# A change to a kernel

A Trainium2 kernel in raw Bass for eight cores. Each change is traced through the code before it is run; then its result is given, and at the end why.

## The inputs

From the reference program:

~~~python
D_MODEL = 1024
BATCH = 8
SEQ = 8192
DEPTH = 2
GRID_W = 64
CTX_LEN = 256
N_MIXERS = 2
EXPAND = 2
D_INNER = EXPAND * D_MODEL
CONV_WIDTH = 31
HEAD_DIM = 128
N_Q_HEADS = D_INNER // HEAD_DIM
N_KV_HEADS = N_Q_HEADS // 4
GROUP = N_Q_HEADS // N_KV_HEADS
KV_DIM = N_KV_HEADS * HEAD_DIM
ROPE_AXIS_DIM = HEAD_DIM // 2
ROPE_THETA = 10000.0
Q_BLOCK = 128
RMS_EPS = 1e-6
LN_EPS = 1e-5
kernel_name = "hybrid_conformer_gqa_prefix_dit"
def setup_inputs(seed: int = 0) -> dict:
    key = jax.random.key(seed)
    ks = jax.random.split(key, 32)
    f32 = jnp.float32
    D, E = D_MODEL, D_INNER
    def nrm(k, shape, scale):
        return jax.random.normal(k, shape, f32) * scale
    return {
        "x": nrm(ks[0], (BATCH, SEQ, D), 1.0),
        "c": nrm(ks[1], (BATCH, D), 1.0),
        "ctx": nrm(ks[2], (BATCH, CTX_LEN, D), 1.0),
        "c_ctx": nrm(ks[3], (D,), 1.0),
        "l0_norm_g": 1.0 + nrm(ks[4], (D,), 0.02),
        "l0_ada_w": nrm(ks[5], (D, 3 * D), D ** -0.5),
        "l0_ada_b": nrm(ks[6], (3 * D,), 0.01),
        "l0_w_in": nrm(ks[7], (D, 3 * E), D ** -0.5),
        "l0_b_in": nrm(ks[8], (3 * E,), 0.01),
        "l0_dw_w": nrm(ks[9], (CONV_WIDTH, E), CONV_WIDTH ** -0.5),
        "l0_dw_b": nrm(ks[10], (E,), 0.01),
        "l0_ln_g": 1.0 + nrm(ks[11], (E,), 0.02),
        "l0_ln_b": nrm(ks[12], (E,), 0.01),
        "l0_w_out": nrm(ks[13], (E, D), E ** -0.5),
        "l0_b_out": nrm(ks[14], (D,), 0.01),
        "l1_norm_g": 1.0 + nrm(ks[15], (D,), 0.02),
        "l1_ada_w": nrm(ks[16], (D, 3 * D), D ** -0.5),
        "l1_ada_b": nrm(ks[17], (3 * D,), 0.01),
        "l1_w_in": nrm(ks[18], (D, 2 * E + 2 * KV_DIM), D ** -0.5),
        "l1_q_norm_g": 1.0 + nrm(ks[19], (HEAD_DIM,), 0.02),
        "l1_k_norm_g": 1.0 + nrm(ks[20], (HEAD_DIM,), 0.02),
        "l1_w_out": nrm(ks[21], (E, D), E ** -0.5),
        "final_norm_g": 1.0 + nrm(ks[22], (D,), 0.02),
    }
~~~

## The kernel

This version passes the check below. Parts that the changes do not touch are left out, as marked.

~~~python
import contextlib
import numpy as np
import concourse.bass as bass
import concourse.mybir as mybir
from concourse.bass_utils import run_bass_kernel_spmd
F32 = mybir.dt.float32
BF16 = mybir.dt.bfloat16
ALU = mybir.AluOpType
AF = mybir.ActivationFunctionType
AX = mybir.AxisListType
D = 1024
E = 2048
NK = 8
NCH = 16
CW = 31
HALO = 15
WIN = 96
CTX = 256
NQH = 16
NKV = 4
KVD = 512
W1C = 2 * E + 2 * KVD
# ... lines 23 to 28 left out
class Buf:
    __slots__ = ("name", "last_write", "reads", "parts", "prev")
    def __init__(self, name=""):
        self.name = name
        self.last_write = None
        self.reads = {}
        self.parts = {}
        self.prev = {}
# ... lines 37 to 44 left out
class FW:
    def __init__(self, nc, stack):
        self.nc = nc
        self.sems = {}
        self.E = {}
        for e in ENGS:
            self.sems[f"tl_{e}"] = stack.enter_context(nc.semaphore(f"tl_{e}"))
            self.E[e] = EngState(e)
            for i in range(N_DMA_SEMS[e]):
                k = f"dq_{e}_{i}"
                self.sems[k] = stack.enter_context(nc.semaphore(k))
                self.E[e].dma_sems.append([k, 0])
    def _collect(self, eng, reads, writes, after=()):
# ... lines 58 to 108 left out
    def op(self, eng, name, kw, reads=(), writes=(), signal=True, args=(), also=None, first=False):
        fn = (lambda e, name=name, args=args, kw=kw: getattr(e, name)(*args, **kw))
        st = self.E[eng]
        waits = self._collect(eng, reads, writes, self._part(also, first, ()))
        if signal:
            st.n += 1
            ev = (f"tl_{eng}", st.n)
        else:
            assert eng == "tensor"
            ev = (f"tl_{eng}", st.n + 1)
        st.queue.append((waits, fn, (f"tl_{eng}", 1) if signal else None))
        self._post(ev, reads, writes)
        if also is not None:
            also.parts[ev[0]] = max(also.parts.get(ev[0], 0), ev[1])
        return ev
    def dma(self, eng, out, in_, reads=(), writes=(), after=(), also=None, first=False, **kw):
        st = self.E[eng]
        slot = st.dma_sems[st.dma_rr % len(st.dma_sems)]
        st.dma_rr += 1
        k = slot[0]
        waits = self._collect(eng, reads, writes, self._part(also if not writes else None, first, after.items() if after else ()))
        if slot[1] > 0 and st.seen.get(k, 0) < slot[1]:
            st.seen[k] = slot[1]
            waits.append((k, slot[1]))
        slot[1] += 16
        ev = (k, slot[1])
        st.queue.append((waits, (lambda e, o=out, i=in_, kw=kw: e.dma_start(out=o, in_=i, **kw)), (k, 16)))
        self._post(ev, reads, writes)
        if also is not None and not writes:
            also.parts[ev[0]] = max(also.parts.get(ev[0], 0), ev[1])
        return ev
# ... lines 140 to 179 left out
class Pool:
    def __init__(self, nc, stack, name, shape, dtype, n, psum=False):
        self.items = []
        for i in range(n):
            mk = nc.psum_tensor if psum else nc.sbuf_tensor
            t = stack.enter_context(mk(f"pl_{name}{i}", shape, dtype))
            self.items.append((t, Buf(f"{name}{i}")))
        self.i = 0
    def get(self):
        it = self.items[self.i % len(self.items)]
        self.i += 1
        return it
class Ring:
    def __init__(self, items):
        self.items = items
        self.i = 0
    def get(self):
        it = self.items[self.i % len(self.items)]
        self.i += 1
        return it
def build_program(L=SEQ):
    assert L % 512 == 0
    NKEY = CTX + L
    NKC = NKEY // 128
    nc = bass.Bass("TRN2", target_bir_lowering=False)
    def din(name, shape):
        return nc.dram_tensor(name, list(shape), F32, kind="ExternalInput").ap()
    x_d = din("x", [L, D]); c_d = din("c", [D]); ctx_d = din("ctx", [CTX, D]); cctx_d = din("c_ctx", [D])
    l0_norm_g = din("l0_norm_g", [D]); l0_ada_w = din("l0_ada_w", [D, 3 * D]); l0_ada_b = din("l0_ada_b", [3 * D])
    l0_w_in = din("l0_w_in", [D, 3 * E]); l0_b_in = din("l0_b_in", [3 * E]); l0_dw_w = din("l0_dw_w", [CW, E])
    l0_dw_b = din("l0_dw_b", [E]); l0_ln_g = din("l0_ln_g", [E]); l0_ln_b = din("l0_ln_b", [E])
    l0_w_out = din("l0_w_out", [E, D]); l0_b_out = din("l0_b_out", [D])
    l1_norm_g = din("l1_norm_g", [D]); l1_ada_w = din("l1_ada_w", [D, 3 * D]); l1_ada_b = din("l1_ada_b", [3 * D])
    l1_w_in = din("l1_w_in", [D, W1C]); l1_q_norm_g = din("l1_q_norm_g", [128]); l1_k_norm_g = din("l1_k_norm_g", [128])
    l1_w_out = din("l1_w_out", [E, D]); final_norm_g = din("final_norm_g", [D])
    ident_d = din("ident", [128, 128]); cos_d = din("rope_cos", [L, 64]); sin_d = din("rope_sin", [L, 64])
# ... lines 216 to 222 stand in the diff
    hT_d = dscr("hT0", [(CTX + L) // 128, 128, NK * 128], BF16)
    vC_d = dscr("vC", [NBCK * WIN + 32, E], BF16)
    vL_d = dscr("vL", [NBLK * WIN + 32, E], BF16)
    coC_d = dscr("coC", [NBCK * WIN, E], F32)
    coL_d = dscr("coL", [NBLK * WIN, E], F32)
    w1in_bf = dscr("w1in_bf", [128, NK, W1C], BF16)
    w1out_bf = dscr("w1out_bf", [128, NCH, D], BF16)
    modrow = dscr("modrow", [2, 2, 3 * D], F32)
    gbrow = dscr("gbrow", [2, D], F32)
    x1_d = dscr("x1", [L, D], F32)
    ctx1_d = dscr("ctx1", [CTX, D], F32)
    qT_d = dscr("qT", [NQH, 128, L], BF16)
    kT_d = dscr("kT", [NKV, 128, NKEY], BF16)
    V_d = dscr("V", [NKV, 128, NKC, 128], BF16)
    szT_d = dscr("szT", [NQH, 128, L], BF16)
    with contextlib.ExitStack() as top:
        fw = FW(nc, top)
        def T(stack, name, shape, dt):
            return stack.enter_context(nc.sbuf_tensor("sb_" + name, list(shape), dt))
        ident = T(top, "ident", [128, 128], F32); identb = T(top, "identb", [128, 128], BF16)
        onesb = T(top, "onesb", [128, 128], BF16)
        binc = T(top, "binc", [128, 3 * NCH], F32);
        mod1 = T(top, "mod1", [128, 2, 16], F32)
        mhalf = T(top, "mhalf", [128, 32], F32)
        Bc = Buf("consts")
        PSALL = top.enter_context(nc.psum_tensor("psall", [128, 4096], F32))
        PSW = [PSALL[:, i * 1024:(i + 1) * 1024] for i in range(4)]
        PS = [PSALL[:, i * 512:(i + 1) * 512] for i in range(8)]
        PB = [Buf(f"ps{i}") for i in range(8)]
        NTC = CTX // 128
        NTL = L // 128
        NBC = -(-CTX // WIN)
# ... lines 255 to 264 stand in the diff
            ebig = T(ph, "ebig", [CW, WIN + 128], BF16); Beb = Buf()
            hq_p = Pool(nc, ph, "hq", [128, NK, 128], BF16, 4)
            t1_p = Pool(nc, ph, "t1", [128, 512], F32, 2)
            th_p = Pool(nc, ph, "th", [128, 512], F32, 2)
            ta_p = Pool(nc, ph, "ta", [128, 512], F32, 2)
            vst_p = Pool(nc, ph, "vst0", [128, 512], BF16, 4)
            vsb_p = Pool(nc, ph, "vsb", [128, NBA, 128], BF16, 2)
            tz_p = Pool(nc, ph, "toep", [128, 128, WIN], BF16, 1)
            co_p = Pool(nc, ph, "cost", [128, NBA, 128], F32, 1)
# ... lines 274 to 282 stand in the diff
            gate_p = Pool(nc, ph, "gatef", [128, D], F32, 1)
            GA = [((PS[0], Buf()), (PS[1], Buf())), ((PS[2], Buf()), (PS[3], Buf()))]
            CV = [(PS[4], Buf()), (PS[5], Buf())]
            TG = [(PS[6], Buf()), (PS[7], Buf())]
            Bmr = [Buf(), Buf()]
# ... lines 288 to 293 stand in the diff
                xt, Bxt = xt_p.get()
                fw.dma("sync", xt[:, :], (x_d if kind else ctx_d)[i * 128:(i + 1) * 128, :], writes=[Bxt])
                return xt, Bxt
            def load_wq(q):
                wq, Bwq = wqs[q % 2], Bwqs[q % 2]
# ... lines 299 to 304 stand in the diff
            def f32v(t):
                return t[:, :, :].rearrange("p a b -> p (a b)").bitcast(F32) if t.dtype == BF16 else t[:, :, :].rearrange("p a b -> p (a b)")
            ada_in = ((l0_ada_w, l0_ada_b), (l1_ada_w, l1_ada_b))
            def ada_load(l, n, buf):
                t, Bt = buf
                v = f32v(t)[:, 0:4096].rearrange("p (k n) -> p k n", k=NK)
                fw.dma("sync", v, ada_in[l][0].rearrange("(p k) n -> p k n", k=NK)[:, :, n * 512:(n + 1) * 512], writes=[Bt])
                return v, Bt
            def ada_rows(l, n, ld, bank):
# ... lines 314 to 317 left out
                fw.dma("sync", ab[:, :], ada_in[l][1][n * 512:(n + 1) * 512].partition_broadcast(2), writes=[Bab])
                for k in range(NK):
                    fw.op("tensor", "matmul", dict(out=ps_[0:2, 0:512], lhsT=condT[:, :, k], rhs=v[:, k, :], start=(k == 0), stop=(k == NK - 1)),
                          reads=[Bt, Bcond], writes=[Bps], signal=(k == NK - 1))
# ... lines 322 to 353 left out
            def background():
# ... lines 355 to 363 left out
                fw.dma("sync", gate[0][:, :], modrow[0, 0, 2 * D:3 * D].partition_broadcast(128), reads=[Bmr[0]], writes=[gate[1]])
                ld = ada_load(1, 0, vsb_p.items[0])
                yield
                for n in range(6):
                    nld = ada_load(1, n + 1, vsb_p.items[(n + 1) % 2]) if n < 5 else None
                    yield
                    ada_rows(1, n, ld, CV[n % 2])
                    ld = nld
                    yield
                for i in range(4):
                    yield from fold(l0_w_out, w0out_bf[0], i, "vector", gate)
                gate = gate_p.get()
                fw.dma("sync", gate[0][:, :], modrow[0, 1, 2 * D:3 * D].partition_broadcast(128), reads=[Bmr[0]], writes=[gate[1]])
                for i in range(4):
                    yield from fold(l0_w_out, w0out_bf[1], i, "gpsimd", gate)
                ada_cols()
                fw.dma("sync", gate[0][:, :], modrow[1, 0, 2 * D:3 * D].partition_broadcast(128), reads=[Bmr[1]], writes=[gate[1]])
                yield
# ... lines 382 to 390 stand in the diff
            fw.dma("sync", craw[:, 0, :], c_d.rearrange("(p k) -> p k", k=NK), writes=[Bcond])
            fw.dma("sync", craw[:, 1, :], cctx_d.rearrange("(p k) -> p k", k=NK), writes=[], also=Bcond)
            abufs = [tz_p.items[0], vsb_p.items[0], vsb_p.items[1], co_p.items[0]]
# ... lines 394 to 396 left out
            fw.dma("sync", ident[:], ident_d, writes=[Bc])
            load_wq(0)
            fw.op("scalar", "activation", dict(out=condT[:], in_=craw[:], func=AF.Silu), reads=[Bcond], writes=[Bcond])
            fw.op("vector", "tensor_copy", dict(out=identb[:], in_=ident[:]), reads=[Bc], writes=[Bc])
            fw.op("vector", "memset", dict(ap=onesb[:], constant=1.0), writes=[Bc])
            fw.op("vector", "memset", dict(ap=mhalf[:, :], constant=-0.5), writes=[Bc])
# ... lines 403 to 407 left out
            fw.op("vector", "tensor_copy", dict(out=ebig[:, WIN:WIN + CW], in_=ident[0:CW, 0:CW]), reads=[Bc], writes=[Beb])
# ... lines 409 to 434 left out
            def front_b(ti):
                xt, Bxt, ss, Bss = xs[ti]
                xb, Bxb = xb_p.get()
# ... lines 438 to 442 left out
            def front_c(ti):
                xb, Bxb = xs.pop(ti)
                ho, Bho = hq_p.get()
# ... lines 446 to 453 left out
            def load_h(ti):
                h, Bh = hq_p.get()
                fw.dma("scalar", h[:].rearrange("p k t -> p (k t)"), hT_d[ti], reads=[Bht[ti]], writes=[Bh])
                return h, Bh
            def conv_steps(q, after):
                def load_v(cg):
                    v, Bv = vsb_p.items[0]
                    c0 = cg * 128
# ... lines 462 to 513 left out
            def glu_tail(p):
                th, Bth, ta, Bta, q, ti = p
# ... lines 516 to 524 left out
            bsteps = None
            bg = background()
            cst = casts()
            for q in range(4):
# ... lines 529 to 541 left out
                for ti in range(len(tiles)):
                    if q == 0:
                        if ti + 4 < len(tiles):
                            xs[ti + 4] = load_x(ti + 4)
                        if ti + 2 < len(tiles):
                            front_r(ti + 2)
                        next(bg, None)
                        if ti == len(tiles) - 2:
                            load_wq(1)
# ... lines 551 to 558 stand in the diff
                    (pg, Bpg), (pa, Bpa) = GA[ti % 2]
                    for (ps_, Bps, off) in ((pg, Bpg, 512), (pa, Bpa, 0)):
                        while q > 0 and acc >= 0.0:
                            step = next(bsteps, None)
# ... lines 563 to 565 left out
                        if q == 0 and off == 0 and ti + 1 < len(tiles):
                            hs[ti + 1] = front_c(ti + 1)
                        acc += PER_SLOT
                        for k in range(NK):
                            fw.op("tensor", "matmul", dict(out=ps_[:, :], lhsT=h[:, k, :], rhs=wqs[q % 2][:, k, off:off + 512], start=(k == 0), stop=(k == NK - 1)),
                                  reads=[Bh, Bwqs[q % 2][k // 2]], writes=[Bps], signal=(k == NK - 1))
# ... lines 572 to 576 left out
                    if q == 0 and ti + 2 < len(tiles):
                        front_b(ti + 2)
                    fw.op("vector", "tensor_tensor", dict(out=ta[:, :], in0=pa[:, :], in1=bag[:, 0:512], op=ALU.add), reads=[Bpa, Bbag], writes=[Bta])
                    tail = (th, Bth, ta, Bta, q, ti)
                    if q == 0 and ti + 3 < len(tiles):
                        front_a(ti + 3)
                glu_tail(tail)
                for g in (bg,) if q == 0 else (bsteps, cst) if q == 2 else (bsteps,):
                    for _ in g:
                        pass
                if q == 0:
                    Bco = co_p.items[0][1]
                    for b in Bch:
# ... lines 590 to 605 stand in the diff
            sl_p = Pool(nc, ph, "sl", [128, E], BF16, 2)
            sz_p = [(T(ph, f"szc{i}", [128, NCH, 512], BF16), [Buf() for _ in range(NCH)]) for i in range(2)]
            wg_p = Pool(nc, ph, "wgt", [128, NCH, 128], BF16, 2)
            xr_p = Pool(nc, ph, "xrc", [128, D], F32, 5)
            ZP = [(PS[0], Buf()), (PS[1], Buf())]
            TP = [(PS[2], Buf()), (PS[3], Buf())]
            OP = [(PS[4], Buf()), (PS[5], Buf())]
            XT = [(PS[6], Buf()), (PS[7], Buf())]
# ... lines 614 to 622 stand in the diff
            def set_gate(ci):
                fw.dma("sync", w0out[:], w0out_bf[ci], writes=[Bw0out])
                fw.dma("sync", gbo[:], gbrow[ci].partition_broadcast(128), writes=[Bg])
            blocks = [(0, 0, NTC)] + [(1, b * 4, 4) for b in range(NTL // 4)]
            def load_hz(bi):
                kind, j0, n = blocks[bi]
                hz, Bhz = hz_p.get()
                g0 = (NTC if kind else 0) + j0
                fw.dma("sync", hz[:, 0:n, :, :].rearrange("p j k t -> p j (k t)"), hT_d[g0:g0 + n].rearrange("j p f -> p j f"), writes=[Bhz])
                return hz, Bhz, n
            zc = [0]
            def z_step(c, hzs, szs):
                hz, Bhz, n = hzs
                sz, Bsz = szs
# ... lines 637 to 647 stand in the diff
                co, Bco = co_p.get(); xr, Bxr = xr_p.get()
                fw.dma("sync", co[:, :], (coL_d if kind else coC_d)[r0:r0 + 128, :], writes=[Bco])
                fw.dma("sync", xr[:, :], (x_d if kind else ctx_d)[r0:r0 + 128, :], writes=[Bxr])
                return dict(co=co, Bco=Bco, xr=xr, Bxr=Bxr, bi=bi, j=j, kind=kind, r0=r0)
            def ln_a(t):
# ... lines 653 to 658 left out
                fw.op("gpsimd", "tensor_tensor", dict(out=mv[:, 3:4], in0=mv[:, 2:3], in1=mhalf[:, 0:1], op=ALU.pow), reads=[Bmv, Bc], writes=[Bmv])
# ... lines 660 to 669 left out
            def tr(t, szs):
                sl, Bsl, j = t["sl"], t["Bsl"], t["j"]
                sz, Bsz = szs
# ... lines 673 to 703 left out
            def h_pre(t):
# ... lines 705 to 708 left out
                fw.op("gpsimd", "tensor_tensor", dict(out=ss[:, :], in0=ss[:, :], in1=mhalf[:, 0:1], op=ALU.pow), reads=[Bss, Bc], writes=[Bss])
                fw.op("vector", "tensor_scalar", dict(out=xn[:, :], in0=xr[:, :], scalar1=ss[:, 0:1], scalar2=None, op0=ALU.mult), reads=[Bxr, Bss], writes=[Bxn])
                t["xn"] = (xn, Bxn)
            def h_tr(t):
                xn, Bxn = t["xn"]
                ho, Bho = ho_p.get()
                ci = 1 - t["kind"]
                for half in range(2):
                    pt, Bpt = XT[half]
                    for kk in range(4):
                        k = half * 4 + kk
                        fw.op("tensor", "transpose", dict(out=pt[:, kk * 128:(kk + 1) * 128], in_=xn[:, k * 128:(k + 1) * 128], identity=ident[:, :]),
                              reads=[Bxn, Bc], writes=[Bpt], signal=(kk == 3))
                    for kk in range(4):
                        k = half * 4 + kk
# ... lines 724 to 742 stand in the diff
                    bi, j = seq[i]
# ... lines 744 to 760 stand in the diff
                    o_step(T_[i - 1])
                    if i < N and T_[i - 1]["kind"] != T_[i]["kind"]:
                        set_gate(0)
                if i + 1 < N:
                    ln_b(T_[i + 1])
                if 1 <= i <= N:
                    o_fin(T_[i - 1])
                    h_pre(T_[i - 1])
# ... lines 769 to 777 stand in the diff
            hs_p = Pool(nc, ph, "hs", [128, 20], F32, 3)
            cs_p = Pool(nc, ph, "cs", [128, 2, 64], F32, 3)
            tab_p = Pool(nc, ph, "tab", [128, 2, 2, 128], F32, 2)
            qr_p = Pool(nc, ph, "qr", [128, 20, 128], BF16, 2)
            qst_p = Pool(nc, ph, "qst", [128, 20, 256], BF16, 2)
            vst_p = Pool(nc, ph, "vst", [128, 4, KVD], BF16, 2)
            szst_p = Pool(nc, ph, "szst", [128, 4, 512], BF16, 2)
            QB = [(PS[i], Buf()) for i in range(3)]
            ZB = [(PS[3 + i], Buf()) for i in range(2)]
            RB = [(PS[5 + i], Buf()) for i in range(3)]
            qc = [0]
            zc = [0]
            blocks = [(0, CTX // 128, True, 0)] + [(b * 512, 4, False, CTX + b * 512) for b in range(L // 512)]
            def load_hT(bi):
                s0, n, is_ctx, key0 = blocks[bi]
                h, Bh = hT_p.get()
# ... lines 794 to 804 stand in the diff
                tab, Btab = tab_p.get()
                for w in range(2):
                    for g in range(2):
                        fw.op("gpsimd", "tensor_tensor", dict(out=tab[:, g, w, :].rearrange("p (a b i) -> p a b i", a=2, b=2), in0=G[:, g, :].rearrange("p (a b i) -> p a b i", a=2, b=2),
                                                              in1=cs[:, w, :].rearrange("p (a i) -> p a i", a=2).unsqueeze(2).to_broadcast([128, 2, 2, 32]), op=ALU.mult),
                              reads=[Bcs, BG], writes=[], also=Btab, first=(w == 0 and g == 0))
                tl["tab"] = (tab, Btab)
            def group(tl, g):
                h, Bh = tl["hT"]
                j = tl["j"]
# ... lines 815 to 822 stand in the diff
                    tl["first"] = False
                    fw.op("scalar", "activation", dict(out=scr[:, g * 4:(g + 1) * 4, :].rearrange("p h d -> p (h d)"), in_=pq[:, :], func=AF.Square),
                          reads=[Bpq], writes=[], also=Bscr, first=f)
                    fw.op("scalar", "copy", dict(out=qk[:, g * 4:(g + 1) * 4, :].rearrange("p h d -> p (h d)"), in_=pq[:, :]),
                          reads=[Bpq], writes=[], also=Bqk, first=f)
                else:
                    vst, Bvst = tl["vst"]
                    fw.op("scalar", "copy", dict(out=vst[:, j, :], in_=pq[:, :]), reads=[Bpq], writes=[], also=Bvst, first=(j == 0))
            def z_step(tl, i):
                h, Bh = tl["hT"]
                c = tl["j"] * 4 + i
                if i == 0:
                    tl["sz"] = szst_p.get()
                sz, Bsz = tl["sz"]
# ... lines 837 to 845 stand in the diff
                    fw.dma("gpsimd", szT_d[c - 3:c + 1, :, s0:s0 + 512].rearrange("c p t -> p c t"), sz[:, :, :], reads=[Bsz])
            def stats(tl):
                nh0 = tl["nh0"]
# ... lines 849 to 853 left out
                fw.op("gpsimd", "tensor_tensor", dict(out=hs[:, nh0:20], in0=hs[:, nh0:20], in1=mhalf[:, nh0:20], op=ALU.pow), reads=[Bhs, Bc], writes=[Bhs])
# ... lines 855 to 878 left out
            def turn(tl, gi):
# ... lines 880 to 883 left out
                for h in range(h0, h1):
                    fw.op("tensor", "transpose", dict(out=pv[:, (h - h0) * 128:(h - h0 + 1) * 128], in_=qr[:, h, :], identity=identb[:, :]),
                          reads=[Bqr, Bc], writes=[Bpt], signal=(h == h1 - 1))
# ... lines 887 to 892 left out
                t0, key0 = tl["t0"] - 128, tl["key0"] - 128
                if not tl["is_ctx"]:
                    fw.dma("gpsimd", qT_d[:, :, t0:t0 + 256].rearrange("h p t -> p h t"), qst[:, 0:16, :], reads=[Bqst])
                fw.dma("gpsimd", kT_d[:, :, key0:key0 + 256].rearrange("h p t -> p h t"), qst[:, 16:20, :], reads=[Bqst])
                if not tl["last"]:
                    return
                vst, Bvst = tl["vst"]
# ... lines 900 to 916 stand in the diff
                    rope(tiles[i - 1])
                old = tiles[i - 2] if i >= 2 else None
                og = ([2] if old["is_ctx"] else [0, 1, 2]) if old else []
                if i < N:
                    tl = tiles[i]
                    bi, j = tl["bi"], tl["j"]
                    if j == 0:
                        tl["vst"] = vst_p.get()
                        if bi >= 1 and bi + 1 < len(blocks):
                            hTs[bi + 1] = load_hT(bi + 1)
                    else:
                        tl["vst"] = tiles[i - 1]["vst"]
                    tl["qst"] = qst_p.get() if j % 2 == 0 else tiles[i - 1]["qst"]
                    if i + 1 < N and not tiles[i + 1]["is_ctx"] and "cs" not in tiles[i + 1]:
                        load_cs(tiles[i + 1])
                    tl["hT"] = hTs[bi]
                    tl["qk"] = qk_p.get()
                    tl["scr"] = scr_p.get()
                    if not tl["is_ctx"]:
                        tables(tl)
                        for gi in range(4):
                            group(tl, gi)
                            z_step(tl, gi)
# ... lines 940 to 947 left out
                else:
                    for gi in og:
# ... lines 950 to 955 stand in the diff
            kT_p = Pool(nc, ph, "kTh", [128, NKEY], BF16, 2)
            V_p = Pool(nc, ph, "Vh", [128, NKC, 128], BF16, 2)
# ... lines 958 to 963 left out
            w_p = [(T(ph, f"wblk{i}", [128, NQH, 512], BF16), [Buf() for _ in range(NQH)]) for i in range(2)]
            xr_p = Pool(nc, ph, "xr3", [128, D], F32, 3)
            junk = T(ph, "junk3", [128, D], BF16); Bjunk = Buf()
            ss_p = Pool(nc, ph, "ss3", [128, 1], F32, 3)
            scale = 128.0 ** -0.5
            NQB = L // 512
            NT3 = -(-NKC // 3)
            assert NT3 >= 4
            FILL0 = min(9, NT3 - 1)
            LAG = 2
# ... lines 974 to 982 stand in the diff
                qb, h = divmod(u, NQH)
                qblk, Bq = q_p.get(); szb, Bszb = szb_p.get()
                fw.dma("sync", qblk[:, :], qT_d[h, :, qb * 512:(qb + 1) * 512], writes=[Bq])
                fw.dma("sync", szb[:, :], szT_d[h, :, qb * 512:(qb + 1) * 512], writes=[Bszb])
                return qblk, Bq, szb, Bszb
# ... lines 988 to 997 left out
            def finish(qb, j):
                xr, Bxr = xrs.pop((qb, j))
                t0 = qb * 512 + j * 128
# ... lines 1001 to 1012 left out
            def proj_unit(h, qb, wb, Bwb, bank, Bbank):
# ... lines 1014 to 1017 left out
                for i in range(8):
# ... lines 1019 to 1030 left out
                    yield
            def make_unit(u, kv, qs, wb, Bwb):
                kTh, BkT, Vh, BV = kv
                qblk, Bq, szb, Bszb = qs
# ... lines 1035 to 1039 left out
                def s_stage(t):
                    st_, Bst_ = SB[srr[0] % 2]
                    srr[0] += 1
                    n = min(3, NKC - 3 * t)
                    for i in range(n):
# ... lines 1045 to 1051 stand in the diff
                    pts[t] = (pT, BpT)
                    if t == 1:
                        p0, Bp0 = pts[0]
# ... lines 1055 to 1063 left out
                def pv_stage(t):
                    pT, BpT = pts.pop(t)
                    n = min(3, NKC - 3 * t)
                    for i in range(n):
                        kc = 3 * t + i
                        fw.op("tensor", "matmul", dict(out=po[:, :], lhsT=Vh[:, kc, :], rhs=pT[:, i * 512:(i + 1) * 512],
                                                       start=(kc == 0), stop=(kc == NKC - 1)),
                              reads=[BV, BpT], writes=[Bpo], signal=(i == n - 1))
# ... lines 1072 to 1074 left out
                def den_stage():
                    fw.op("tensor", "matmul", dict(out=po[:, :], lhsT=onesb[:, :], rhs=acc[:, 0:512], start=True, stop=True),
                          reads=[Bc, Bacc], writes=[Bpo])
                    rden, Brd = rden_p.get()
                    fw.op("vector", "reciprocal", dict(out=rden[:, :], in_=po[:, :]), reads=[Bpo], writes=[Brd])
                    fw.op("vector", "tensor_tensor", dict(out=wb[:, h, :], in0=osb[:, :], in1=rden[:, :], op=ALU.mult),
# ... lines 1081 to 1088 stand in the diff
            nkv = None
            wb, Bwb = w_p[0]
            wprev = None
            for u in range(NU):
# ... lines 1093 to 1098 left out
                cur = make_unit(u, kv, qs.pop(u), wb, Bwb)
# ... lines 1100 to 1162 left out
def kernel(**inputs):
    x = np.asarray(inputs["x"])
    B, L, _ = x.shape
# ... lines 1166 to 1172 left out
~~~

## The check

Each version is built for the chip and then run in the instruction-level simulator with its race detector on. The run must end, and the outputs must be finite and agree with the reference within bounds. A version can fail by a data race, a semaphore race, a deadlock, NaN or inf, wrong values, a read of memory that it has not written, or a refusal by the build. The simulator fills memory that was never written with NaN and refuses most reads of bytes that still belong to an earlier tile.

## Change 1, to the kernel above

~~~diff
--- before.py
+++ after.py
@@ -216,7 +216,7 @@
     out_d = nc.dram_tensor("out", [L, D], F32, kind="ExternalOutput").ap()
     def dscr(name, shape, dt):
         return nc.dram_tensor(name, list(shape), dt).ap()
-    w0z_bf = dscr("w0z_bf", [128, NK, E], BF16)
+    sz0_d = dscr("sz0", [1 + L // 512, 128, NCH, 512], BF16)
     w0out_bf = dscr("w0out_bf", [2, 128, NCH, D], BF16)
     NBCK, NBLK = -(-CTX // WIN), -(-L // WIN)
     hT1_d = dscr("hT1", [(CTX + L) // 128, 128, NK * 128], BF16)
@@ -255,10 +255,14 @@
         NBL = -(-L // WIN)
         NB = NBC + NBL
         NBA = max(NB, 64)
+        mid = top.enter_context(contextlib.ExitStack())
+        wqs = [T(mid, f"wq{i}", [128, NK, 1024], BF16) for i in range(2)]
+        hzb = [T(mid, f"hzb{i}", [128, 4, NK, 128], BF16) for i in range(2)]
+        PRE = [16, 14] + [6 if b < 12 else 0 for b in range(2, 1 + L // 512)]
+        Bh1 = [Buf() for _ in range((CTX + L) // 128)]
         with contextlib.ExitStack() as ph:
             stage = Pool(nc, ph, "stage", [48, 128], F32, 2)
             craw = T(ph, "craw", [128, 2, NK], F32); condT = T(ph, "condT", [128, 2, NK], F32); Bcond = Buf()
-            wqs = [T(ph, f"wq{i}", [128, NK, 1024], BF16) for i in range(2)]
             Bwqs = [[Buf() for _ in range(NK // 2)] for _ in range(2)]
             bag = T(ph, "bag", [128, 1024], F32); Bbag = Buf()
             dwb = T(ph, "dwb", [CW, E], BF16); Bdw = Buf()
@@ -274,9 +278,11 @@
             dwbb_p = Pool(nc, ph, "dwbb", [128, 128], F32, 2)
             xt_v = wqs[1][:, :, :].rearrange("p k n -> p (k n)").bitcast(F32)
             xt_p = Ring([(xt_v[:, i * D:(i + 1) * D], Bwqs[1][i]) for i in range(4)])
-            jk = T(ph, "jk", [128, D], BF16); Bjk = Buf()
-            xb_p = Pool(nc, ph, "xb", [128, D], BF16, 3)
-            gm_b = T(ph, "gmb", [128, D], F32); sh_b = T(ph, "shb", [128, D], F32); Bgm = Buf()
+            xj = hzb[0][:, :, :, :].rearrange("p j k t -> p j (k t)")
+            xb_p = Ring([(xj[:, i, :], Buf()) for i in range(3)])
+            jk = xj[:, 3, :]; Bjk = Buf()
+            gms = hzb[1][:, :, :, :].rearrange("p j k t -> p (j k t)").bitcast(F32)
+            gm_b = gms[:, 0:D]; sh_b = gms[:, D:2 * D]; Bgm = Buf()
             ssq = Pool(nc, ph, "ssq", [128, 1], F32, 4)
             row_p = Pool(nc, ph, "row", [2, 512], F32, 1)
             ab_p = Pool(nc, ph, "abr", [2, 512], F32, 2)
@@ -288,6 +294,7 @@
             Bch = [Buf(), Buf()]
             tiles = [(0, i) for i in range(NTC)] + [(1, i) for i in range(NTL)]
             Bht = [Buf() for _ in tiles]
+            HB = [[Bjk] + [b for _, b in xb_p.items], [Bgm]]
             Bz0 = Buf()
             def load_x(ti):
                 kind, i = tiles[ti]
@@ -299,6 +306,10 @@
                 for k in range(NK):
                     fw.dma("gpsimd", wq[:, k, :].rearrange("p (s n) -> p s n", s=2), l0_w_in[k * 128:(k + 1) * 128, 0:2 * E].rearrange("p (s n) -> p s n", s=2)[:, :, q * 512:(q + 1) * 512],
                            writes=[] if k % 2 else [Bwq[k // 2]], also=Bwq[k // 2] if k % 2 else None)
+            def load_wz(i, ks):
+                for k in ks:
+                    fw.dma("gpsimd", wqs[i][:, k, :], l0_w_in[k * 128:(k + 1) * 128, 2 * E + i * 1024:2 * E + (i + 1) * 1024],
+                           writes=[] if k % 2 else [Bwqs[i][k // 2]], also=Bwqs[i][k // 2] if k % 2 else None)
             def load_bag(q):
                 fw.dma("sync", bag[:, 0:512], l0_b_in[q * 512:(q + 1) * 512].partition_broadcast(128), writes=[Bbag])
                 fw.dma("sync", bag[:, 512:1024], l0_b_in[E + q * 512:E + (q + 1) * 512].partition_broadcast(128), writes=[], also=Bbag)
@@ -382,9 +393,6 @@
                 for i in range(4):
                     yield from fold(l1_w_out, w1out_bf, i, "gpsimd", gate)
             def casts():
-                for k in range(NK):
-                    fw.dma("gpsimd", w0z_bf[:, k, :], l0_w_in[k * 128:(k + 1) * 128, 2 * E:3 * E])
-                    yield
                 for k in range(NK):
                     fw.dma("gpsimd", w1in_bf[:, k, :], l1_w_in[k * 128:(k + 1) * 128, :])
                     yield
@@ -551,8 +559,11 @@
                     else:
                         if ti + 2 < len(tiles):
                             hs[ti + 2] = load_h(ti + 2)
-                        if q < 3 and ti == 6:
-                            load_wq(q + 1)
+                        if ti == 6:
+                            if q < 3:
+                                load_wq(q + 1)
+                            else:
+                                load_wz(0, range(NK))
                         if q < 3 and ti % 3 == 0:
                             next(cst, None)
                     h, Bh = hs.pop(ti)
@@ -590,16 +601,57 @@
                         for k, v in [*b.reads.items()] + ([b.last_write] if b.last_write else []):
                             Bco.reads[k] = max(Bco.reads.get(k, 0), v)
                 bsteps = conv_steps(q, done)
-            for _ in bsteps:
+            zblocks = [(0, NTC)] + [(NTC + b * 4, 4) for b in range(NTL // 4)]
+            NZ = min(12, len(zblocks))
+            ZT = [GA[0][0], GA[0][1], GA[1][0], GA[1][1]]
+            zn = [0]
+            def z_load(bi, slot):
+                g0, n = zblocks[bi]
+                Bs = HB[slot]
+                fw.dma("gpsimd", hzb[slot][:, 0:n, :, :].rearrange("p j k t -> p j (k t)"), hT_d[g0:g0 + n].rearrange("j p f -> p j f"),
+                       reads=[Bht[g] for g in range(g0, g0 + n)], writes=Bs)
+                return hzb[slot], Bs[0], n
+            def z_early(bi, c, h):
+                hz, Bhz, n = h
+                pz, Bpz = ZT[zn[0] % 4]
+                zn[0] += 1
+                for k in range(NK):
+                    fw.op("tensor", "matmul", dict(out=pz[:, 0:n * 128].rearrange("p (j t) -> p j t", t=128), lhsT=wqs[c // 8][:, k, (c % 8) * 128:(c % 8 + 1) * 128], rhs=hz[:, 0:n, k, :],
+                                                   start=(k == 0), stop=(k == NK - 1)),
+                          reads=[Bwqs[c // 8][k // 2], Bhz], writes=[Bpz], signal=(k == NK - 1))
+                st_, Bst_ = vst_p.get()
+                fw.op("scalar", "activation", dict(out=st_[:, 0:n * 128], in_=pz[:, 0:n * 128], func=AF.Silu, bias=binc[:, 2 * NCH + c:2 * NCH + c + 1]),
+                      reads=[Bpz, Bc], writes=[Bst_])
+                fw.dma("scalar", sz0_d[bi, :, c, 0:n * 128], st_[:, 0:n * 128], reads=[Bst_])
+            def z_all():
+                order = list(range(2, NZ)) + [0, 1]
+                h = {order[0]: z_load(order[0], 0), order[1]: z_load(order[1], 1)}
+                m = 0
+                for p, bi in enumerate(order):
+                    hh = h.pop(bi)
+                    for c in range(PRE[bi]):
+                        z_early(bi, c, hh)
+                        m += 1
+                        if m in (3, 6, 9, 12):
+                            load_wz(1, range(m * 2 // 3 - 2, m * 2 // 3))
+                        yield
+                    if p + 2 < len(order):
+                        h[order[p + 2]] = z_load(order[p + 2], p % 2)
+            zs = z_all()
+            for i, _ in enumerate(bsteps):
+                g = i % 50
+                for _ in range(2 if g in (24, 25) else 1 if g % 4 == 1 else 0):
+                    next(zs, None)
+            for _ in zs:
                 pass
             fw.barrier()
             fw.flush()
         with contextlib.ExitStack() as ph:
-            w0z = T(ph, "w0z", [128, NK, E], BF16); Bwz = [Buf() for _ in range(4)]
+            Bwz = [Buf() for _ in range(2)]
             w0out = T(ph, "w0out", [128, NCH, D], BF16); Bw0out = Buf()
             lngb = T(ph, "lngb", [128, E], F32); lnbb = T(ph, "lnbb", [128, E], F32); Bln = Buf()
             gbo = T(ph, "gbo_b", [128, D], F32); Bg = Buf()
-            hz_p = Pool(nc, ph, "hz", [128, 4, NK, 128], BF16, 2)
+            hz_p = Ring([(t, Buf()) for t in hzb])
             co_p = Pool(nc, ph, "col", [128, E], F32, 3)
             st_p = Pool(nc, ph, "bst", [128, 4, 6], F32, 2)
             mv_p = Pool(nc, ph, "mv", [128, 4], F32, 3)
@@ -614,9 +666,6 @@
             xn_p = Pool(nc, ph, "xn", [128, D], F32, 2)
             ss_p = Pool(nc, ph, "ssc", [128, 1], F32, 3)
             ho_p = Pool(nc, ph, "hoc", [128, NK, 128], BF16, 2)
-            def load_wz():
-                for i in range(4):
-                    fw.dma("sync", w0z[:, :, i * 512:(i + 1) * 512], w0z_bf[:, :, i * 512:(i + 1) * 512], writes=[Bwz[i]])
             def load_ln():
                 fw.dma("sync", lngb[:], l0_ln_g.partition_broadcast(128), writes=[Bln])
                 fw.dma("sync", lnbb[:], l0_ln_b.partition_broadcast(128), writes=[], also=Bln)
@@ -637,11 +686,16 @@
                 pz, Bpz = ZP[zc[0] % 2]
                 zc[0] += 1
                 for k in range(NK):
-                    fw.op("tensor", "matmul", dict(out=pz[:, 0:n * 128].rearrange("p (j t) -> p j t", t=128), lhsT=w0z[:, k, c * 128:(c + 1) * 128], rhs=hz[:, 0:n, k, :],
+                    fw.op("tensor", "matmul", dict(out=pz[:, 0:n * 128].rearrange("p (j t) -> p j t", t=128), lhsT=wqs[c // 8][:, k, (c % 8) * 128:(c % 8 + 1) * 128], rhs=hz[:, 0:n, k, :],
                                                    start=(k == 0), stop=(k == NK - 1)),
-                          reads=[Bwz[c // 4], Bhz], writes=[Bpz], signal=(k == NK - 1))
+                          reads=[Bwz[c // 8], Bhz], writes=[Bpz], signal=(k == NK - 1))
                 fw.op("scalar", "activation", dict(out=sz[:, c, 0:n * 128], in_=pz[:, 0:n * 128], func=AF.Silu, bias=binc[:, 2 * NCH + c:2 * NCH + c + 1]),
                       reads=[Bpz, Bc], writes=[Bsz[c]])
+            def load_sz(bi):
+                n, m = blocks[bi][2], PRE[bi]
+                if m:
+                    sz, Bsz = sz_p[bi % 2]
+                    fw.dma("sync", sz[:, 0:m, 0:n * 128], sz0_d[bi, :, 0:m, 0:n * 128], writes=Bsz[0:m])
             def load_tile(bi, j):
                 kind, j0, n = blocks[bi]
                 r0 = (j0 + j) * 128
@@ -724,19 +778,27 @@
                         fw.op("scalar", "activation", dict(out=ho[:, k, :], in_=pt[:, kk * 128:(kk + 1) * 128], func=AF.Identity, scale=mod1[:, ci, 8 + k:9 + k], bias=mod1[:, ci, k:k + 1]),
                               reads=[Bpt, Bc], writes=[], also=Bho, first=(k == 0))
                 g = t["r0"] // 128 + (NTC if t["kind"] else 0)
-                fw.dma("gpsimd", hT1_d[g], ho[:].rearrange("p k t -> p (k t)"), reads=[Bho])
+                fw.dma("gpsimd", hT1_d[g], ho[:].rearrange("p k t -> p (k t)"), reads=[Bho], writes=[Bh1[g]])
+            def w1_prefetch():
+                for i, (c0, c1) in enumerate(((2048, 3072), (0, 1024))):
+                    fw.dma("sync", wqs[i][:, :, :], w1in_bf[:, :, c0:c1], writes=[Bwz[i]])
+            def h1_prefetch():
+                for i in range(2):
+                    g0, n = ((0, NTC), (NTC, 4))[i]
+                    fw.dma("sync", hzb[i][:, 0:n, :, :].rearrange("p j k t -> p j (k t)"), hT1_d[g0:g0 + n].rearrange("j p f -> p j f"),
+                           reads=Bh1[g0:g0 + n], writes=[hz_p.items[i][1]])
             seq = [(bi, j) for bi, (kind, j0, n) in enumerate(blocks) for j in range(n)]
             N = len(seq)
             T_ = {}
-            hz = {0: load_hz(0)}
-            load_wz()
+            hz = {0: None}
             T_[0] = load_tile(*seq[0])
             load_ln()
             hz[1] = load_hz(1)
+            load_sz(0)
+            set_gate(1)
             T_[1] = load_tile(*seq[1])
-            set_gate(1)
-            for c in range(NCH):
-                z_step(c, hz[0], sz_p[0])
+            load_sz(1)
+            hz[2] = load_hz(2)
             ln_a(T_[0]); ln_b(T_[0])
             for i in range(N + 2):
                 if i < N:
@@ -744,17 +806,23 @@
                     n = blocks[bi][2]
                     if i + 2 < N:
                         T_[i + 2] = load_tile(*seq[i + 2])
+                    if i == N - 1:
+                        h1_prefetch()
                     if i + 1 < N:
                         ln_a(T_[i + 1])
                     if bi + 1 < len(blocks):
-                        per = NCH // n
-                        for c in range(j * per, (j + 1) * per):
+                        cs = list(range(PRE[bi + 1], NCH))
+                        for c in cs[j * len(cs) // n:(j + 1) * len(cs) // n]:
                             z_step(c, hz[bi + 1], sz_p[(bi + 1) % 2])
                         if j == n - 1:
-                            hz.pop(bi)
-                            if bi + 2 < len(blocks):
-                                hz[bi + 2] = load_hz(bi + 2)
+                            hz.pop(bi + 1)
+                            if bi + 3 < len(blocks):
+                                hz[bi + 3] = load_hz(bi + 3)
+                            if bi + 1 == len(blocks) - 1:
+                                w1_prefetch()
                     tr(T_[i], sz_p[bi % 2])
+                    if j == n - 1 and bi + 2 < len(blocks):
+                        load_sz(bi + 2)
                 if i >= 2:
                     h_tr(T_.pop(i - 2))
                 if 1 <= i <= N:
@@ -769,9 +837,19 @@
             fw.barrier()
             fw.flush()
         with contextlib.ExitStack() as ph:
-            w1in = T(ph, "w1in", [128, NK, W1C], BF16); Bw1 = [Buf() for _ in range(4)]
+            w1b = T(ph, "w1in", [128, NK, 3072], BF16); Bw1 = [Buf() for _ in range(5)]
+            def w1(k, c0, c1):
+                if c0 < 1024:
+                    return wqs[1][:, k, c0:c1]
+                if c0 < 2048:
+                    return w1b[:, k, c0 - 1024:c1 - 1024]
+                if c0 < 3072:
+                    return wqs[0][:, k, c0 - 2048:c1 - 2048]
+                return w1b[:, k, c0 - 2048:c1 - 2048]
+            def w1_bufs(c0):
+                return [] if c0 < 1024 or 2048 <= c0 < 3072 else [Bw1[0]] if c0 < 2048 else [Bw1[1 + (c0 - 3072) // 512]]
             G = T(ph, "gqk", [128, 2, 128], F32); BG = Buf()
-            hT_p = Pool(nc, ph, "hT2", [128, 4, NK, 128], BF16, 2)
+            hT_p = Ring([(t, Buf()) for t in hzb])
             qk_p = Pool(nc, ph, "qk", [128, 20, 128], F32, 2)
             scr_p = Pool(nc, ph, "scr", [128, 20, 128], F32, 2)
             rb_p = Pool(nc, ph, "rb", [128, 20, 128], F32, 1)
@@ -794,11 +872,11 @@
                 g0 = key0 // 128
                 fw.dma("sync", h[:, 0:n, :, :].rearrange("p j k t -> p j (k t)"), hT1_d[g0:g0 + n].rearrange("j p f -> p j f"), writes=[Bh])
                 return h, Bh
-            def load_cs(tl):
+            def load_cs(tl, eng="sync"):
                 cs, Bcs = cs_p.get()
                 t0 = tl["t0"]
-                fw.dma("sync", cs[:, 0, :], cos_d[t0:t0 + 128, :], writes=[Bcs])
-                fw.dma("sync", cs[:, 1, :], sin_d[t0:t0 + 128, :], writes=[], also=Bcs)
+                fw.dma(eng, cs[:, 0, :], cos_d[t0:t0 + 128, :], writes=[Bcs])
+                fw.dma(eng, cs[:, 1, :], sin_d[t0:t0 + 128, :], writes=[], also=Bcs)
                 tl["cs"] = (cs, Bcs)
             def tables(tl):
                 cs, Bcs = tl["cs"]
@@ -815,8 +893,8 @@
                 pq, Bpq = QB[qc[0] % 3]
                 qc[0] += 1
                 for k in range(NK):
-                    fw.op("tensor", "matmul", dict(out=pq[:, :], lhsT=h[:, j, k, :], rhs=w1in[:, k, g * 512:(g + 1) * 512], start=(k == 0), stop=(k == NK - 1)),
-                          reads=[Bh] + Bw1, writes=[Bpq], signal=(k == NK - 1))
+                    fw.op("tensor", "matmul", dict(out=pq[:, :], lhsT=h[:, j, k, :], rhs=w1(k, g * 512, (g + 1) * 512), start=(k == 0), stop=(k == NK - 1)),
+                          reads=[Bh] + w1_bufs(g * 512), writes=[Bpq], signal=(k == NK - 1))
                 if g < 5:
                     qk, Bqk = tl["qk"]; scr, Bscr = tl["scr"]
                     f = tl["first"]
@@ -837,9 +915,9 @@
                 pz, Bpz = ZB[zc[0] % 2]
                 zc[0] += 1
                 for k in range(NK):
-                    fw.op("tensor", "matmul", dict(out=pz[:, :].rearrange("p (j t) -> p j t", t=128), lhsT=w1in[:, k, 3072 + c * 128:3072 + (c + 1) * 128], rhs=h[:, :, k, :],
+                    fw.op("tensor", "matmul", dict(out=pz[:, :].rearrange("p (j t) -> p j t", t=128), lhsT=w1(k, 3072 + c * 128, 3072 + (c + 1) * 128), rhs=h[:, :, k, :],
                                                    start=(k == 0), stop=(k == NK - 1)),
-                          reads=[Bh] + Bw1, writes=[Bpz], signal=(k == NK - 1))
+                          reads=[Bh] + w1_bufs(3072 + c * 128), writes=[Bpz], signal=(k == NK - 1))
                 fw.op("scalar", "activation", dict(out=sz[:, i, :], in_=pz[:, :], func=AF.Silu), reads=[Bpz], writes=[], also=Bsz, first=(i == 0))
                 if i == 3:
                     s0 = tl["t0"] - tl["j"] * 128
@@ -900,17 +978,17 @@
                 kc0 = tl["key0"] // 128 - j
                 for h in range(NKV):
                     fw.dma("gpsimd", V_d[h, :, kc0:kc0 + j + 1, :], vst[:, 0:j + 1, h * 128:(h + 1) * 128], reads=[Bvst])
-            hTs = {0: load_hT(0)}
-            for i, (c0, c1) in enumerate(((2048, 3072), (0, 1024), (1024, 2048), (3072, W1C))):
-                fw.dma("sync", w1in[:, :, c0:c1], w1in_bf[:, :, c0:c1], writes=[Bw1[i]])
-            hTs[1] = load_hT(1)
-            fw.dma("sync", G[:, 0, :], l1_q_norm_g.partition_broadcast(128), writes=[BG])
-            fw.dma("sync", G[:, 1, :], l1_k_norm_g.partition_broadcast(128), writes=[], also=BG)
+            hTs = {i: (*hT_p.get(), blocks[i][1])[0:2] for i in range(2)}
+            for i, (c0, c1) in ((1, (3072, 3584)), (0, (1024, 2048)), (2, (3584, 4096)), (3, (4096, 4608)), (4, (4608, 5120))):
+                o = 1024 if c0 < 2048 else 2048
+                fw.dma("sync", w1b[:, :, c0 - o:c1 - o], w1in_bf[:, :, c0:c1], writes=[Bw1[i]])
+            fw.dma("scalar", G[:, 0, :], l1_q_norm_g.partition_broadcast(128), writes=[BG])
+            fw.dma("scalar", G[:, 1, :], l1_k_norm_g.partition_broadcast(128), writes=[], also=BG)
             tiles = []
             for bi, (s0, n, is_ctx, key0) in enumerate(blocks):
                 for j in range(n):
                     tiles.append(dict(bi=bi, j=j, last=(j == n - 1), is_ctx=is_ctx, t0=s0 + j * 128, key0=key0 + j * 128, nh0=16 if is_ctx else 0, first=True))
-            load_cs(tiles[CTX // 128])
+            load_cs(tiles[CTX // 128], "scalar")
             N = len(tiles)
             for i in range(N + 2):
                 if 1 <= i <= N:
@@ -950,6 +1028,7 @@
                         turn(old, gi)
             fw.barrier()
             fw.flush()
+        mid.close()
         with contextlib.ExitStack() as ph:
             w1out = T(ph, "w1out", [128, NCH, D], BF16); Bwo = Buf()
             fng = T(ph, "fng", [128, D], F32); Bfn = Buf()
@@ -974,9 +1053,12 @@
             SB = [(PSALL[:, 0:1536], Buf()), (PSALL[:, 1536:3072], Buf())]
             OB = [(PS[6], Buf()), (PS[7], Buf())]
             srr = [0]
+            KS = 9 * 128
+            kv_r = Ring([((kT_p.items[i][0], [Buf(), Buf()]), V_p.items[i]) for i in range(2)])
             def load_kv(hk):
-                kTh, BkT = kT_p.get(); Vh, BV = V_p.get()
-                fw.dma("sync", kTh[:, :], kT_d[hk], writes=[BkT])
+                (kTh, BkT), (Vh, BV) = kv_r.get()
+                fw.dma("sync", kTh[:, 0:KS], kT_d[hk, :, 0:KS], writes=[BkT[0]])
+                fw.dma("sync", kTh[:, KS:NKEY], kT_d[hk, :, KS:NKEY], writes=[BkT[1]])
                 fw.dma("sync", Vh[:, :, :], V_d[hk], writes=[BV])
                 return kTh, BkT, Vh, BV
             def load_q(u):
@@ -1045,7 +1127,7 @@
                         kc = 3 * t + i
                         fw.op("tensor", "matmul", dict(out=st_[:, i * 512:(i + 1) * 512], lhsT=kTh[:, kc * 128:(kc + 1) * 128], rhs=qblk[:, :],
                                                        start=True, stop=True),
-                              reads=[BkT, Bq], writes=[Bst_], signal=(i == n - 1))
+                              reads=[BkT[0 if kc < 9 else 1], Bq], writes=[Bst_], signal=(i == n - 1))
                     pT, BpT = p_p.get()
                     fw.op("scalar", "activation", dict(out=pT[:, 0:n * 512], in_=st_[:, 0:n * 512], func=AF.Exp, scale=scale),
                           reads=[Bst_], writes=[BpT])
@@ -1081,8 +1163,9 @@
                           reads=[Bo, Brd], writes=[Bwb[h]])
                 return s_stage, pv_stage, den_stage
             NU = NQB * NQH
+            qs = {0: load_q(0)}
             kv = load_kv(0)
-            qs = {0: load_q(0), 1: load_q(1)}
+            qs[1] = load_q(1)
             fw.dma("sync", w1out[:], w1out_bf, writes=[Bwo])
             fw.dma("sync", fng[:], final_norm_g.partition_broadcast(128), writes=[Bfn])
             prev = None
~~~

### Trace

1. Hunks in order.
 - DRAM: `w0z_bf` goes, `sz0_d` [17,128,16,512] bf16 comes (L=8192).
 - `mid` stack: `wqs`, `hzb`, `PRE`, `Bh1`.
 - `xb`, `jk`, `gm_b`, `sh_b` become views of `hzb`.
 - `HB` groups their Bufs.
 - `load_wz(i, ks)` fills `wqs`; the `w0z_bf` casts go; `load_wz(0)` at q=3, ti=6.
 - `z_load`, `z_early`, `z_all` use PS[0..3], `vst_p`, `sz0_d`.
 - Phase 2: no `w0z`; `hz_p` is a Ring over `hzb`; z from `wqs`; `load_sz`; two prefetches; shifted hz indices.
 - Phase 3: `w1b`, `w1()`, `w1_bufs`, Ring `hT_p`, G and first cs on the scalar queue.
 - `mid.close()`; attention: kT in two pieces, loads reordered.

2. Space. Phase 1 loses jk 2048 + xb 3·2048 + gm/sh 2·4096 = 16384 bytes per partition and gains `hzb` 2·(4·8·128·2) = 16384. Phase 2 loses w0z 32768 and hz 16384, and keeps wqs 32768 and hzb 16384. Phase 3 had w1in 81920; now w1b 49152 + wqs 32768 = 81920, and hT2 equals hzb. No phase grows. `mid` is entered last on `top` and each `ph` of phases 1 to 3 closes before `mid.close()`, so nesting order holds.

3. Views. `xj` is [128,4,1024]; xb takes rows 0..2, jk row 3. `gms` is 8192 bytes read as 2048 fp32; `gm_b` is 0:1024, `sh_b` 1024:2048. Disjoint and exactly full. The fp32 view starts at the tensor start. Do left-out uses need a tensor object rather than an AP? `xt_v` slices already travel through a Ring as `xt[:, :]`, and slicing an AP the same way works here.

4. First z weights. At q=3, `wqs[1]` is in use and `wqs[0]` was last read at q=2. `load_wz(0, range(8))` writes `Bwqs[0][k // 2]` at even k and joins with `also` at odd k, the form of `load_wq`. Readers of q=2 are recorded on those Bufs. Columns are 2E + i·1024, rows k·128, the layout removed with `w0z_bf`. Casting fp32 to bf16 from gpsimd is what the Trainium skill's DMA page requires (SWDGE only).

5. Second half. `load_wz(1, range(m * 2 // 3 - 2, m * 2 // 3))`: m=3 gives k 0,1; m=6 gives 2,3; m=9 gives 4,5; m=12 gives 6,7. Is `wqs[1]` read before that? Order is 2..11, 0, 1. Blocks 2..11 use c<6, `wqs[0]` only, 60 steps. Block 0 reaches c=8 at step 69, long after m=12. Matmuls read `Bwqs[c // 8][k // 2]`. The q=3 GLU matmuls read the same Bufs, so the overwrite waits for them. Closed.

6. `z_load` slots. Initial: block 2 slot 0, block 3 slot 1; after p=0, block 4 goes to slot 0. `writes=Bs` names all of HB[slot]: Bjk and three xb Bufs, or Bgm. Could front-end reads of `xb` be missed? All xb Bufs are in HB[0]. Matmuls record their reads on `Bs[0]`, and the next load into the slot writes that Buf, so it waits. hT0 reads carry `Bht[g]`. The final trip, p=11 (block 1, 14 steps), loads nothing more. Closed by `writes=Bs`.

7. z output. `ZT` takes the existing GA tuples with their Bufs, so the first z group on each of PS[0..3] waits for the last GLU reader of that bank. Four banks rotate; the matmul waits for the activation four steps back. Conv is given CV and TG on PS[4..7]; its left-out lines cannot be checked for bank use, but q=1..3 already interleave conv with GLU on GA. N is 512 fp32, one bank, or 256 for block 0. The staging tile comes from `vst_p` with its Buf, written by ACT and then read by the scalar DMA, whose wait is on the ACT event. `binc` is read under `Bc`; its load is in left-out lines, early by the Buf's use as constants.

8. Unsignalled events. An unsignalled matmul records n+1. If a z group falls inside a conv group, n+1 becomes the z group's last matmul, which is later on TensorE; the Trainium skill's TensorE page says matmuls complete in program order. The event is late rather than early. No false release.

9. Phase boundary. `sz0_d` carries no Buf, and `wqs` is read in phase 2 through fresh `Bwz`. This rests on `fw.barrier()` waiting for outstanding DMAs. Its body is left out. Evidence on the page: `load_tile` reads `coL_d` and `load_hz` reads `hT_d` after the barrier with no Buf, so DRAM writes have to be complete there. Whether every queue is drained is not printed; residual risk only.

10. Phase 2 hz indices. `hz[1]` takes hzb[0], `hz[2]` hzb[1]. Tile (0,0) makes c=14 of block 1, tile (0,1) c=15; then pop 1 and `load_hz(3)` into hzb[0] under the Buf those matmuls read. Block 1: cs=6..15, split 2,3,2,3, covers ten. Block 11 prepares block 12 with PRE=0: sixteen steps, four per tile. Block 15 prepares 16, then `hz.pop(16)`. Every block gets PRE early plus the rest.

11. `load_sz`. Block 0: 16 chunks by 256 columns, as written by `z_early` with n=2. Block 1: 14 chunks into `sz_p[1]`. After `tr` of block bi's last tile, `load_sz(bi + 2)` writes `Bsz[0:m]` of the same parity buffer. Is `tr` of that tile recorded earlier? Yes, the line above. The first z_step for block bi+2 writes c≥6, disjoint. The sync queue stalls only on work whose own loads are earlier on that queue, so no cycle arises.

12. Prefetches. `w1_prefetch` is issued once at block 15's last tile, after the last z_step; writes on `Bwz[i]` wait for those matmuls. w1in_bf was finished in phase 1: `cst` is drained at q=2. `h1_prefetch` at i=65 reads `Bh1[0:2]` and `Bh1[2:6]`, which `h_tr` wrote by i=7; it writes under `hz_p.items[i][1]`, the Bufs of blocks 15 and 16. Both loads complete before phase 3 only by the same barrier as step 9.

13. Phase 3 mapping. Columns 0..1023 → wqs[1]; 1024..2047 → w1b 0..1023; 2048..3071 → wqs[0]; 3072..5119 → w1b 1024..3071. Prefetch pairs i=0 with 2048 and i=1 with 0: agrees. Loads fill w1b 1024:1536 under Bw1[1], 0:1024 under Bw1[0], then 2,3,4; z c=15 reads 4992, giving index 1+3=4. Agrees. Each 512 or 128 slice stays in one piece.

14. `hTs` comprehension: `(t, Buf, n)[0:2]` gives (t, Buf), and advances the Ring twice. Block 0 is hzb[0], block 1 hzb[1], matching groups 0..1 and 2..5. Load of block 2 takes hzb[0] under the Buf block 0's groups read. First cs and G are on the scalar queue with Bufs kept.

15. Attention. `kv_r` yields two Bufs per kT. KS=1152 is chunk 9, and t=3 begins at kc=9, so `BkT[0 if kc < 9 else 1]` matches the bytes. Both halves are rewritten under their own Buf. Left-out lines are not seen to use `BkT`. `mid.close()` follows barrier and flush, so reused bytes have no live access.

16. Weighing: no printed line fails. The riskiest new access is phase 3's unguarded read of `wqs` and `hzb`, filled by sync DMAs late in phase 2; `fw.barrier()` closes it, on the evidence of step 9. Next is the phase 1 reuse of `hzb`, closed by `writes=Bs`. Values keep the same weights, bias and bf16 rounding. The forecast is a pass.

Verdict before the run: it passes the check (chance of passing: 88 in 100).

### Result

The version passed the check. It also gave the right result on a Trainium2 chip.

## Why change 1 passed

A near version was refused by the build:

~~~text
AssertionError: ran out of SBUF while allocating tensor sb_wblk0 (dt.bfloat16[128, 16, 512]); need 16384B, have 14752B (base=214592, top=229344)
  line 1245, in kernel: _CACHE[key] = build_program(L)
  line 1037, in build_program: w_p = [(T(ph, f"wblk{i}", [128, NQH, 512], BF16), [Buf() for _ in range(NQH)]) for i in range(2)]
  line 241, in T: return stack.enter_context(nc.sbuf_tensor("sb_" + name, list(shape), dt))
~~~

From that version to this one:

~~~diff
--- before.py
+++ after.py
@@ -256,6 +256,7 @@
         NB = NBC + NBL
         NBA = max(NB, 64)
-        wqs = [T(top, f"wq{i}", [128, NK, 1024], BF16) for i in range(2)]
-        hzb = [T(top, f"hzb{i}", [128, 4, NK, 128], BF16) for i in range(2)]
+        mid = top.enter_context(contextlib.ExitStack())
+        wqs = [T(mid, f"wq{i}", [128, NK, 1024], BF16) for i in range(2)]
+        hzb = [T(mid, f"hzb{i}", [128, 4, NK, 128], BF16) for i in range(2)]
         PRE = [16, 14] + [6 if b < 12 else 0 for b in range(2, 1 + L // 512)]
         Bh1 = [Buf() for _ in range((CTX + L) // 128)]
@@ -626,14 +627,15 @@
                 order = list(range(2, NZ)) + [0, 1]
                 h = {order[0]: z_load(order[0], 0), order[1]: z_load(order[1], 1)}
-                load_wz(1, range(0, 2))
+                m = 0
                 for p, bi in enumerate(order):
                     hh = h.pop(bi)
                     for c in range(PRE[bi]):
                         z_early(bi, c, hh)
+                        m += 1
+                        if m in (3, 6, 9, 12):
+                            load_wz(1, range(m * 2 // 3 - 2, m * 2 // 3))
                         yield
                     if p + 2 < len(order):
                         h[order[p + 2]] = z_load(order[p + 2], p % 2)
-                    if 1 <= p <= 3:
-                        load_wz(1, range(2 * p, 2 * p + 2))
             zs = z_all()
             for i, _ in enumerate(bsteps):
@@ -781,4 +783,5 @@
                 for i, (c0, c1) in enumerate(((2048, 3072), (0, 1024))):
                     fw.dma("sync", wqs[i][:, :, :], w1in_bf[:, :, c0:c1], writes=[Bwz[i]])
+            def h1_prefetch():
                 for i in range(2):
                     g0, n = ((0, NTC), (NTC, 4))[i]
@@ -804,4 +807,6 @@
                     if i + 2 < N:
                         T_[i + 2] = load_tile(*seq[i + 2])
+                    if i == N - 1:
+                        h1_prefetch()
                     if i + 1 < N:
                         ln_a(T_[i + 1])
@@ -1024,4 +1029,5 @@
             fw.barrier()
             fw.flush()
+        mid.close()
         with contextlib.ExitStack() as ph:
             w1out = T(ph, "w1out", [128, NCH, D], BF16); Bwo = Buf()
~~~

The easiest place to break is the attention phase, which uses none of the shared buffers. `wqs` takes 2·16384 = 32768 bytes per partition and `hzb` 2·8192 = 16384, together 49152. Here they are allocated on `mid`, and `mid.close()` runs after phase 3's barrier and flush, before the attention tensors are made.

The near version allocated both on `top`, so they stayed reserved to the end. Its build stopped at `sb_wblk0`: need 16384 bytes, have 14752 (229344 − 214592), which is 1632 short. Taking the 49152 bytes away puts that base at 165440. Both `wblk` tensors then end at 198208, and `xr3` (12288) and `junk3` (2048) bring it to 212544, with small statistics tiles besides. That is 16800 bytes under the top.

The deciding rule comes from the code and the message: a tensor holds its bytes until its stack closes, and a tensor that does not fit is refused. Releasing the bytes is safe because each reader of `wqs` and `hzb` is issued before the preceding `fw.barrier()`. The barrier's body is left out, so that part rests on the passing run.

The near diff also moves the `load_wz(1, ...)` calls and splits off `h1_prefetch`. Its refusal says nothing about those lines.

The trace in hindsight. The forecast was right. Step 2 (stack nesting, equal sums for phases 1 to 3) and step 15 (`mid.close()`) carried the space question. Neither added up the attention phase, the one where the near version ran out, and step 16 ranked the barrier as the main risk instead.

Step 11 is false in "The first z_step for block bi+2 writes c≥6". For blocks 12 to 16 `PRE` is 0, so it begins at c=0. That stays safe because `if m:` then issues no load.

Steps 9 and 12 rested on the left-out barrier body, and step 7 on left-out conv lines. The pass settles that the tested schedule shows no fault there. The correct chip run supports the same for that run, without proving every timing.

To carry over. When buffers are lifted out of a phase's stack to be shared by several phases, add their bytes to every later phase until the stack that holds them closes, including phases that do not use them.
